# A change to a kernel

A Trainium2 kernel in raw Bass. Each change is traced through the code before it is run; then its result is given, and at the end why.

## The inputs

From the reference program:

~~~python
D_MODEL = 1024
BATCH = 1
SEQ = 256
DEPTH = 2
ATT_HEADS = 8
ATT_QK_DIM = 64
ATT_V_DIM = 2 * ATT_QK_DIM
ATT_QK_WIDTH = ATT_HEADS * 2 * ATT_QK_DIM
ATT_WIDTH = ATT_HEADS * ATT_V_DIM
Q_BLOCK = 128
ROPE_THETA = 10000.0
LAMBDA_STD = 0.1
CONV_WIDTH = D_MODEL
CONV_TAPS = 31
CONV_LN_EPS = 1e-5
RWKV_WIDTH = D_MODEL
RWKV_HEAD_DIM = 64
RWKV_HEADS = RWKV_WIDTH // RWKV_HEAD_DIM
DECAY_LORA = 64
AAA_LORA = 64
GATE_LORA = 128
RWKV_GN_EPS = 64e-5
ATT_IN = 2 * ATT_QK_WIDTH + ATT_WIDTH
CONV_IN = 2 * CONV_WIDTH
RWKV_IN = 3 * RWKV_WIDTH + DECAY_LORA + AAA_LORA + GATE_LORA
N_BRANCH = 3
GATE_IN = N_BRANCH * D_MODEL
C_IN = ATT_IN + CONV_IN + RWKV_IN + GATE_IN
PEER_HEADS = 8
PEER_TOPK = 16
N_KEYS = 128
N_EXPERTS = N_KEYS * N_KEYS
PEER_QUERY_DIM = 256
PEER_HALF = PEER_QUERY_DIM // 2
PEER_CHUNK = 128
NORM_EPS = 1e-6
MAX_POS_OFFSET = 4096
kernel_name = "hybrid_gated_diffattn_conformer_rwkv7_peer"
~~~

The reference program's inputs, by name, type and shape:

~~~text
x: float32 [1, 256, 1024]
c: float32 [1, 1024]
positions: int32 [1, 256]
w_ada: float32 [2, 1024, 6144]
b_ada: float32 [2, 6144]
norm1_g: float32 [2, 1024]
w_in: float32 [2, 1024, 11520]
lam_q1: float32 [2, 64]
lam_k1: float32 [2, 64]
lam_q2: float32 [2, 64]
lam_k2: float32 [2, 64]
att_head_g: float32 [2, 8, 128]
w_att_o: float32 [2, 1024, 1024]
conv_w: float32 [2, 31, 1024]
conv_b: float32 [2, 1024]
conv_ln_g: float32 [2, 1024]
conv_ln_b: float32 [2, 1024]
w_conv_o: float32 [2, 1024, 1024]
rwkv_mu: float32 [2, 3328]
rwkv_w0: float32 [2, 1024]
rwkv_w2: float32 [2, 64, 1024]
rwkv_a0: float32 [2, 1024]
rwkv_a2: float32 [2, 64, 1024]
rwkv_g2: float32 [2, 128, 1024]
rwkv_k_k: float32 [2, 1024]
rwkv_k_a: float32 [2, 1024]
rwkv_r_k: float32 [2, 16, 64]
rwkv_gn_g: float32 [2, 1024]
rwkv_gn_b: float32 [2, 1024]
w_rwkv_o: float32 [2, 1024, 1024]
w_out: float32 [2, 1024, 1024]
norm2_g: float32 [2, 1024]
peer_w_q: float32 [2, 1024, 2048]
peer_key1: float32 [2, 128, 128]
peer_key2: float32 [2, 128, 128]
peer_u: float32 [2, 16384, 1024]
peer_v: float32 [2, 16384, 1024]
final_g: float32 [1024]
~~~

## The kernel

This version passes the check below. Parts that the changes do not touch are left out, as marked.

~~~python
from contextlib import ExitStack
import concourse.bass as bass
from concourse import mybir
import numpy as np
P = 128
T = 256
D = 1024
KD = D // P
TT = T // P
DEPTH = 2
H = 8
RH = 16
HN = 64
TAPS = 31
KEYS = 128
EPS = 1e-6
LN_EPS = 1e-5
GN_EPS = 64e-5
DECAY = float(np.exp(-0.5))
N_ADA, N_GATE, N_O = 2 * D // T, 12, 4
GATES_IN_ATT, GATES_LATE = 6, 4
ADA = 0
# ... lines 23 to 36 stand in the diff
PAIRS = CHUNKS // 2
# ... lines 38 to 45 stand in the diff
                  ("ln_g", 8), ("ln_b", 8), ("mu", 26), ("w0", 8), ("a0", 8), ("k_k", 8), ("k_a", 8), ("r_k", 8),
                  ("gn_g", 8), ("gn_b", 8), ("lam", 256), ("lam_init", 2), ("keys", 256)):
    PRM[_name] = (_n, _n + _w)
    _n += _w
N_PRM = _n
CST = {}
_n = 0
for _name, _w in (("ident", 128), ("ones", 128), ("head_ones", 128), ("pair_mask", 512), ("merge_mask", 3 * 128), ("block_mask", 8),
                  ("causal", 256), ("iota", 128), ("scan_keep", 256), ("inv_freq", 1), ("eps", 3)):
# ... lines 55 to 70 left out
def gate_steps(c):
    for tt in range(TT):
# ... lines 73 to 105 left out
class Chain:
    def __init__(self, eng, sem):
        self.eng, self.sem, self.n = eng, sem, 0
    def join(self, ins):
        self.sent(ins)
        self.settle()
    def sent(self, ins):
        self.n += 1
        ins.then_inc(self.sem, 1)
    def settle(self):
        self.eng.wait_ge(self.sem, self.n)
def build(nc, stream, prm_dram, cst_dram, pos_dram, c_dram, fg_dram, x_dram, out_dram):
# ... lines 118 to 120 left out
    with ExitStack() as ctx:
# ... lines 122 to 128 left out
        ring = sb("ring", [P, SLOTS, BLK])
# ... lines 130 to 140 left out
        small = sb("small", [P, 256])
        route = sb("route", [P, 3, T])
        ps = ctx.enter_context(nc.psum_tensor("ps", [P, 8, 512], F32))
        def K(name):
            return cst[:, CST[name][0]:CST[name][1]]
        def V(name, i=None):
            a, b = PRM[name]
            return prm[:, a:b] if i is None else prm[:, a + i:a + i + 1]
        def view(off, *shape):
            n = int(np.prod(shape))
            ap = R[:, off:off + n]
            if len(shape) == 1:
                return ap
            names = "abcd"[:len(shape)]
            return ap.rearrange(f"p ({' '.join(names)}) -> p {' '.join(names)}", **{k: s for k, s in zip(names, shape)})
# ... lines 156 to 158 left out
        def hot_part(off, *shape):
            flat = hot[:, :, :, :].rearrange("p a b c -> p (a b c)")[:, off:off + int(np.prod(shape))]
            names = "abcd"[:len(shape)]
            return flat.rearrange(f"p ({' '.join(names)}) -> p {' '.join(names)}", **{k: s for k, s in zip(names, shape)})
        ident, ones, head_ones = K("ident"), K("ones"), K("head_ones")
        blk = [ring[:, s, :].rearrange("p (k m) -> p k m", k=KD) for s in range(SLOTS)]
        eps = [cst[:, CST["eps"][0] + i:CST["eps"][0] + i + 1] for i in range(3)]
        gates = view(0, 24, T)
        merged = view(6144, KD, T)
        rw = view(8192, 26, T)
        qk = view(14848, 8, 2, T)
        vtok = view(18944, TT, D)
        upad = view(20992, KD, T + TAPS - 1)
        cy = view(23280, KD, T)
        zraw = view(25328, 2, 2, T + 1)
        glu = view(26356, 2, T)
        ropet = view(26868, 2, 2, 2, T)
        sc = view(25328, 4, T)
# ... lines 177 to 185 stand in the diff
        kkT = view(0, KD, T)
        bonus, yT = view(0, KD, T), view(2048, KD, T)
        rv = view(8192 + 4096, KD, T)
        vt = view(8192, TT, D)
        bt = view(8192 + 2048, D)
        kt = view(8192 + 3072, D)
        Gm = ((view(14848, 4, 4, P), view(16896, 4, 4, P)),
              (view(12288, 4, 4, P), hot_part(0, 4, 4, P)))
        pre = (hot_part(0, HALF_MATS, P), view(2048, HALF_MATS, P))
# ... lines 195 to 201 left out
        rhs_u = hT[:, 4:6, :].rearrange("p a (b c) -> p (a b) c", c=HN)[:, 0:8, :]
        uu = hT[:, 6:8, :].rearrange("p a (b c) -> p (a b) c", c=HN)[:, 0:8, :]
        smid = view(32256, 4, HN)
# ... lines 205 to 208 left out
        cand = view(8704, TT, 16, 16)
        cwk = view(9216, TT, 16, 16)
        tv = view(9728, 2 * TT * H, 16)
        ti = view(10240, 2 * TT * H, 16)
        tif = view(10752, 2 * TT * H, 16)
        top = view(11264, TT * H, 16)
        seli = view(11520, TT * H, 16)
        ab = view(11776, 2, T)
        abf = view(12288, 2, T)
        i12 = view(12800, TT, 3, P)
# ... lines 219 to 227 left out
        u_hi, u_lo = peer("u_hi", 16384, U_DEEP, D), peer("u_lo", 19456, U_DEEP, D)
        h_hi, h_lo = peer("h_hi", 22528, KD, T), peer("h_lo", 24576, KD, T)
        act_s = view(26624, 4, T)
        v_hi, v_lo = peer("v_hi", 0, V_DEEP, D), peer("v_lo", 4096, V_DEEP, D)
        c_row, a_row = view(8192, ROWS_DEEP, T), view(9216, ROWS_DEEP, T)
        w_hi, w_lo = over(hot_at, "w_hi", 512, 2, T), over(hot_at, "w_lo", 1024, 2, T)
        gates_dram = nc.dram_tensor("gate_rows", (KEYS, P, T), F32, kind="Internal").ap()
        diag_dram = nc.dram_tensor("diag_blocks", (2, P // SUB, HALF_MATS, SUB, SUB), F32, kind="Internal").ap()
# ... lines 236 to 242 stand in the diff
        stag = sb("stag", [P, 2, 3, 16])
        zero = sb("zero", [P, P])
        landed = [sem(f"block_landed{s}") for s in range(SLOTS)]
        used = sem("block_used")
        ada_used = sem("late_ada_used")
        lora_used = sem("lora_used")
        bank_read = [sem(f"bank_read{b}") for b in range(4)]
# ... lines 250 to 252 left out
        names = ("squares", "sumsq", "root", "h_ready", "ada_sum", "zraw_read", "glu_ready", "rope_added", "scores",
                 "scores_read", "masked", "probs", "maps", "maps_T", "maps_T_copied", "att_out", "att_out_copied", "att_root", "att_recip", "att_sums", "att_normed", "ln_mm", "ln_root",
                 "lora_mm", "lora_read", "tok_T", "tok_T_copied", "pairs_mm", "pairs_masked", "z1_mm", "z1_copied", "ct_ready",
                 "dxy_mm", "dxy_added", "pre_mm", "pre_copied", "small_done", "expanded", "rhs_mm", "rhs_copied", "u_mm", "u_copied", "y_mm", "y_copied", "s_mm", "s_copied",
                 "key_mm", "key_read", "route_T", "route_copied", "hot_ready", "gates_mm", "gates_copied", "s_ready", "s_gelu",
                 "acc_ready", "red_mm", "kk_squares", "kk_sums", "kk_root", "kk_recip", "kk_spread", "bonus_mm", "pre_ready", "ar_ready", "gn_mm", "gn_root", "zeroed", "lam_sum", "lam_exp", "att_squares", "conv_act", "lora_act",
                 "gn_squares", "ln_squares", "bonus_prod", "rwkv_out", "merged_ready", "normed", "ln_affine", "decay_sums",
                 "decays", "centred", "top_shifted", "top_exp", "route_ready", "staged", "c_silu", "zh_hi", "zh_split", "kk_unit",
                 "zw_hi", "zw_lo", "half_stored", "rest_stored", "u_hi",
                 "u_lo", "v_hi", "v_lo", "w_raw", "w_hi", "w_split", "mixed", "h_split")
        S = {n: sem(n) for n in names}
# ... lines 264 to 268 left out
        diag_in = sem("diag_landed")
        small_out = sem("small_stored")
        small_in = sem("small_landed")
        act_out = [sem(f"act_stored{i}") for i in range(4)]
        cleared = [c_in, *diag_out, diag_in, small_out, small_in, ada_used, lora_used, *row_in, *act_out, *landed, used, *bank_read, pe_ch, act_ch, dve_ch, pool_ch, prm_in, stage, *S.values()]
        block = ctx.enter_context(nc.Block())
# ... lines 275 to 282 stand in the diff
                return MIX_O - Z + 2 * N_O + GATES_LATE + (n - OUT) // 2
            return MIX_O - Z + 4 * N_O + GATES_LATE + n - W_Q
        def taken(n):
            return n + 1 - sum(m <= n for m in ADA_LATE + (LORA,))
        def bank(n):
            return gi(n) % 4
        def bank_wait(eng, n):
            if gi(n) // 4:
                eng.wait_ge(bank_read[bank(n)], gi(n) // 4)
        def was_read(eng, n):
            eng.wait_ge(bank_read[bank(n)], gi(n) // 4 + 1)
        def pair(n):
            return ps[:, bank(n), :].rearrange("p (a t) -> p a t", a=2)
        def gate_tiles(n):
            i = n - Z_GATE if n < MIX_O else N_GATE - GATES_LATE + n - LATE_GATE
            return gates[:, 2 * i:2 * i + 2, :]
        def gate_block(u):
            return Z_GATE + u - 1 if 1 <= u <= GATES_IN_ATT else None
        def own_half(b):
            def one(s):
                return ps[:, b, s * P + s % 2 * HN:s * P + s % 2 * HN + HN]
            return bass.AP(one(0).tensor, one(0).offset, [one(0).ap[0], [2 * P, 2], [P + HN, 2], [1, HN]])
        class Stages:
            def __init__(self, eng):
                self.eng, self.k = eng, 0
            def meet(self):
                self.k += 1
                self.eng.drain().then_inc(stage, 1)
                self.eng.wait_ge(stage, 4 * self.k)
# ... lines 312 to 324 left out
        def _(sp):
            sp.dma_start(cst[:, :], cst_dram).then_inc(cst_in, 16)
            sp.dma_start(small[:, :].bitcast(I32), pos_dram).then_inc(cst_in, 16)
            sp.dma_start(fg[:, :], fg_dram).then_inc(cst_in, 16)
            sp.dma_start(xT[:, :, :], x_dram).then_inc(cst_in, 16)
            with sp.Fori(0, DEPTH) as l:
                sp.dma_start(prm[:, :], prm_dram[l]).then_inc(prm_in, 16)
                sp.dma_start(c_row1, c_dram).then_inc(c_in, 16)
                for n in range(SLOTS):
                    sp.dma_start(ring[:, n, :], stream[l * BLOCKS + n]).then_inc(landed[n], 16)
                with sp.Fori(1, MIX_O // SLOTS) as g:
                    for j in range(SLOTS):
                        sp.wait_ge(used, g * SLOTS + (j - SLOTS + 1))
                        sp.dma_start(ring[:, j, :], stream[l * BLOCKS + g * SLOTS + j]).then_inc(landed[j], 16)
                def emptied(n):
                    if n in ADA_LATE:
                        sp.wait_ge(ada_used, ADA_LATE.index(n) + 1)
                    elif n == LORA:
                        sp.wait_ge(lora_used, 1)
                    else:
                        sp.wait_ge(used, taken(n))
                def load(n):
                    sp.dma_start(ring[:, n % SLOTS, :], stream[l * BLOCKS + n]).then_inc(landed[n % SLOTS], 16)
# ... lines 348 to 357 left out
                for n in range(MIX_O // SLOTS * SLOTS, RELAY):
                    if n == MIX_O + 2:
                        sp.wait_ge(S["att_squares"], 1)
                        sp.dma_start(c_row2, c_dram).then_inc(c_in, 16)
# ... lines 362 to 380 left out
                sp.dma_start(c_row2, c_dram).then_inc(c_in, 16)
# ... lines 382 to 413 left out
        def _(pe):
            mm = nc.tensor.matmul
            def arrived(n):
                pe.wait_ge(landed[n % SLOTS], 16 * (n // SLOTS + 1))
            def project(n, src, token_major=False):
                arrived(n)
                bank_wait(pe, n)
                w, o = blk[n % SLOTS], pair(n)
                for a in range(2):
                    for k in range(KD):
                        if token_major:
                            ins = mm(o[:, a, :], src[:, k, a * P:(a + 1) * P], w[:, k, :], start=k == 0, stop=k == KD - 1)
                        else:
                            ins = mm(o[:, a, :], w[:, k, a * P:(a + 1) * P], src[:, k, :], start=k == 0, stop=k == KD - 1)
                ins.then_inc(used, 1)
            def project_split(n, token_major=False):
                pe.wait_ge(S["zw_lo"], n - Z + 1)
                bank_wait(pe, n)
                o, wh, wl = pair(n), zw_hi[:, (n - Z) % 3], zw_lo[:, n % SLOTS]
                for a in range(2):
                    cols = slice(a * P, (a + 1) * P)
# ... lines 435 to 440 left out
                ins.then_inc(used, 1)
# ... lines 442 to 451 left out
            with pe.Fori(0, DEPTH) as l:
                st = Stages(pe)
# ... lines 454 to 459 left out
                for u in range(8):
# ... lines 461 to 473 left out
                    for j in range(2):
                        for kt_ in range(tt + 1):
                            ins = nc.tensor.transpose(ps[:, 6 + j, T + kt_ * P:T + (kt_ + 1) * P],
                                                      at[:, j, kt_ * P:(kt_ + 1) * P], ident)
                    ins.then_inc(S["maps_T"], 1)
                    pe.wait_ge(S["maps_T_copied"], u + 1)
                    for j in range(2):
                        h = 2 * b + j
                        for kt_ in range(tt + 1):
                            ins = mm(ps[:, 4, T + j * P:T + (j + 1) * P], vtok[:, kt_, h * P:(h + 1) * P], atT[:, j, kt_, :],
                                     start=kt_ == 0, stop=kt_ == tt)
                    ins.then_inc(S["att_out"], 1)
                st.meet()
                total_sum(cy, 0)
                pe.wait_ge(S["att_squares"], 1)
                for h in range(H):
                    for tt in range(TT):
                        i = tt * H + h
                        ins = mm(ps[:, 4, i:i + 1], sqw[:, h, tt * P:(tt + 1) * P], ones[:, 0:1], start=True, stop=True)
                ins.then_inc(S["att_sums"], 1)
                project(MIX_O - 2, hT)
                pe.wait_ge(S["ln_squares"], 1)
                total_sum(csq, 1)
                pe.wait_ge(S["att_recip"], 1)
                for h in range(H):
                    for tt in range(TT):
                        i = tt * H + h
                        ins = mm(ps[:, 4 + h // 2, h % 2 * T + tt * P:h % 2 * T + (tt + 1) * P],
                                 small[:, 128 + i:129 + i].broadcast_to([P, P]), ident, start=True, stop=True)
# ... lines 503 to 553 stand in the diff
                for i in range(2 * HALF_MATS):
                    tt, p = i % 4 // 2, i // GRP * 2 + i % 2
                    hb = HN * (i // 4 % 2)
                    rows, toks = slice(hb, hb + HN), slice(tt * P, (tt + 1) * P)
                    if i >= HALF_MATS and i % 4 == 0:
                        pe.wait_ge(S["pre_copied"], i // 4 - 3)
# ... lines 560 to 565 stand in the diff
                for u in range(8):
                    if u >= 2:
                        pe.wait_ge(S["tok_T_copied"], u - 1)
                    src = rv if u < 4 else (Bh if u < 6 else Kh)
                    for q in range(4):
                        if u < 4:
                            tt, m = u // 2, (u % 2) * 4 + q
                        else:
                            tt, m = 0, (u % 2) * 4 + q
                        ins = nc.tensor.transpose(ps[:, 4 + u % 2, q * P:(q + 1) * P], src[:, m, tt * P:(tt + 1) * P], ident)
                    ins.then_inc(S["tok_T"], 1)
                project(LATE_GATE + 3, hT)
                pe.wait_ge(S["tok_T_copied"], 8)
                was_read(pe, LATE_GATE + 2)
                was_read(pe, LATE_GATE + 3)
                def pairs(g, *which):
                    for s in which if g < 4 else ():
                        tt, h = s // 4, 4 * g + s % 4
                        hb, p = HN * (h % 2), h // 2
                        rows, toks = slice(hb, hb + HN), slice(tt * P, (tt + 1) * P)
                        if g * GRP + s >= 4:
                            pe.wait_ge(S["pairs_masked"], g * GRP + s - 3)
                        rhs = AR[rows, p, tt, :, :].rearrange("p a b -> p (a b)")
                        mm(ps[:, s % 4, 0:T], Bh[rows, p, toks], rhs, start=True, stop=True)
                        mm(ps[:, s % 4, T:2 * T], Kh[rows, p, toks], rhs, start=True, stop=True).then_inc(S["pairs_mm"], 1)
                def gn_sums(g, src, b):
                    for a in range(2):
                        ins = mm(ps[:, b, a * T:(a + 1) * T], head_ones, src[:, a, :], start=True, stop=True)
# ... lines 594 to 747 left out
        def _(act):
            A = nc.scalar.activation
            def norm_root(count):
                A(sqx, xT[:, :, :], ACT.Square).then_inc(S["squares"], 1)
                act.wait_ge(S["sumsq"], count)
                A(rstd[:, :], ps[:, 4, 0:T], ACT.Sqrt, bias=eps[0], scale=1.0 / D).then_inc(S["root"], 1)
# ... lines 754 to 757 left out
            with act.Fori(0, DEPTH) as l:
                st, ch = Stages(act), Chain(act, act_ch)
# ... lines 760 to 763 left out
                A(small[:, 102:104], small[:, 100:102], ACT.Exp).then_inc(S["lam_exp"], 1)
                def block_hi(n):
# ... lines 766 to 768 left out
                    if n >= Z + 3:
                        act.wait_ge(used, n - 2)
                    A(zw_hi[:, (n - Z) % 3], blk[n % SLOTS], ACT.Copy).then_inc(S["zw_hi"], 1)
# ... lines 772 to 776 left out
                for n in range(Z, Z_GATE):
                    if not Z_QK <= n < Z_V:
                        act.wait_ge(used, n + 1)
                    if n < Z_RWKV:
# ... lines 781 to 783 left out
                        A(glu[:, i % 2, :], pair(n)[:, 1, :], ACT.Sigmoid).then_inc(S["glu_ready"], 1)
                    elif n < Z_QK:
# ... lines 786 to 788 left out
                        A(zraw[:, i % 2, :, 1:T + 1], pair(n), ACT.Copy).then_inc(bank_read[bank(n)], 1)
                    elif n >= Z_V:
                        i = n - Z_V
                        A(vtok[:, :, i * T:(i + 1) * T], pair(n), ACT.Copy).then_inc(bank_read[bank(n)], 1)
                    block_hi(n + 3)
                st.meet()
                def gate(n):
                    act.wait_ge(used, taken(n))
                    A(gate_tiles(n), pair(n), ACT.Sigmoid).then_inc(bank_read[bank(n)], 1)
                for u in range(8):
# ... lines 799 to 801 left out
                    for g4 in range(4):
                        ins = A(sc[:, g4, 0:nk], sc[:, g4, 0:nk], ACT.Exp, bias=small[:, g4:g4 + 1],
                                accum_out=small[:, 8 + g4:9 + g4])
# ... lines 805 to 810 left out
                    A(atT[:, :, 0:tt + 1, :], ps[:, 6:8, T:].rearrange("p j (k q) -> p j k q", k=2)[:, :, 0:tt + 1, :],
                      ACT.Copy).then_inc(S["maps_T_copied"], 1)
                    act.wait_ge(S["att_out"], u + 1)
                    A(ao[:, 2 * b:2 * b + 2, tt * P:(tt + 1) * P],
                      ps[:, 4, T:].rearrange("p (j q) -> p j q", j=2), ACT.Copy).then_inc(S["att_out_copied"], 1)
                st.meet()
# ... lines 817 to 852 stand in the diff
                for i in range(8):
                    act.wait_ge(S["pre_mm"], i + 1)
                    A(pre[i // 4][:, i % 4 * 4:i % 4 * 4 + 4, :], ps[:, i % 4, :].rearrange("p (s q) -> p s q", s=4), ACT.Copy)\
                        .then_inc(S["pre_copied"], 1)
                gate(LATE_GATE + 2)
                for u in range(8):
# ... lines 859 to 863 left out
                    A(dst, ps[:, 4 + u % 2, :], ACT.Copy).then_inc(S["tok_T_copied"], 1)
                gate(LATE_GATE + 3)
                def gn_square(g):
# ... lines 867 to 871 left out
                    A(gn_sq[g], yT[:, 2 * g:2 * g + 2, :], ACT.Square).then_inc(S["gn_squares"], 1)
                def gn_sqrt(g):
                    act.wait_ge(S["gn_mm"], 2 * g + 2)
                    A(gn_sq[g], ps[:, 5, :].rearrange("p (a t) -> p a t", a=2), ACT.Sqrt, bias=eps[2], scale=1.0 / HN).then_inc(S["gn_root"], 1)
                for g in range(4):
                    for lev in range(LEVELS):
                        for half in range(2):
                            act.wait_ge(S["z1_mm"], (g * LEVELS + lev) * 2 + half + 1)
                            A(Z1[:, half * 4:half * 4 + 4, :], ps[:, 4 + half, :].rearrange("p (s q) -> p s q", s=4), ACT.Copy)\
                                .then_inc(S["z1_copied"], 1)
                    for tt in range(TT):
# ... lines 883 to 886 left out
                        A(rhs_u[:, 0:4, :].rearrange("p (j a) i -> p j a i", a=2), own_half(6), ACT.Copy).then_inc(S["rhs_copied"], 1)
                        act.wait_ge(S["u_mm"], e + 1)
                        A(uu[:, 0:4, :].rearrange("p (j a) i -> p j a i", a=2), own_half(7), ACT.Copy).then_inc(S["u_copied"], 1)
                        act.wait_ge(S["y_mm"], e + 1)
                        A(yT[:, 2 * g:2 * g + 2, tt * P:(tt + 1) * P], ps[:, 6, 0:T].rearrange("p (s q) -> p s q", s=2),
                          ACT.Copy).then_inc(S["y_copied"], 1)
# ... lines 893 to 898 left out
                A(c_row2, c_row2, ACT.Silu).then_inc(S["c_silu"], 1)
                st.meet()
                norm_root(2)
                for h in range(H + 1):
                    if h < H:
                        n = W_Q + h
                        act.wait_ge(used, taken(n))
                        A(q2[:, 2 * h:2 * h + 2, :], pair(n), ACT.Copy).then_inc(bank_read[bank(n)], 1)
                    if h:
                        act.wait_ge(S["key_mm"], h)
                        A(scs[:, h - 1, :, :], ps[:, 4 + (h - 1) % 4, :].rearrange("p (a t) -> p a t", a=4), ACT.Copy).then_inc(S["key_read"], 1)
                def u_high(c):
# ... lines 911 to 914 left out
                    A(u_hi[:, c % U_DEEP, :], ring[:, n % SLOTS, (c % 2) * D:(c % 2 + 1) * D], ACT.Copy).then_inc(S["u_hi"], 1)
                def v_high(c):
# ... lines 917 to 920 left out
                    A(v_hi[:, c % V_DEEP, :], ring[:, n % SLOTS, (c % 2) * D:(c % 2 + 1) * D], ACT.Copy).then_inc(S["v_hi"], 1)
# ... lines 922 to 926 left out
                def gate_copy(s):
# ... lines 928 to 931 left out
                    A(C[:, :, t:t + 4], ps[:, 4 + s % 4, :].rearrange("p (t i) -> p i t", t=4), ACT.Copy).then_inc(S["gates_copied"], 1)
# ... lines 933 to 939 left out
                for c in range(CHUNKS):
# ... lines 941 to 948 left out
                    if c == TOP_AT:
                        act.wait_ge(S["top_shifted"], 1)
                        A(top, top, ACT.Exp).then_inc(S["top_exp"], 1)
# ... lines 952 to 963 left out
        def _(dve):
# ... lines 965 to 999 left out
            with dve.Fori(0, DEPTH) as l:
                st, ch = Stages(dve), Chain(dve, dve_ch)
# ... lines 1002 to 1005 left out
                vec.tensor_reduce(small[:, 100:102], prod, X, ALU.add).then_inc(S["lam_sum"], 1)
                dve.wait_ge(S["c_silu"], 1)
                with dve.Fori(0, N_ADA // SLOTS) as g:
                    for j in range(SLOTS):
# ... lines 1010 to 1013 left out
                        ins.then_inc(used, 1)
                    dve.wait_ge(used, g * SLOTS + SLOTS)
# ... lines 1016 to 1022 left out
                def late_ada(j):
                    n = ADA_LATE[j]
                    dve.wait_ge(landed[n % SLOTS], 16 * (n // SLOTS + 1))
                    if j:
                        dve.wait_ge(ada_used, j)
                    for a in range(2):
                        i = (2 * j + a) % 8
                        ins = vec.tensor_tensor_reduce(ada_prod2[:, a], ring[:, n % SLOTS, a * D:(a + 1) * D], c_row2, 1.0, 0.0, ALU.mult, ALU.add,
                                                       ada_acc[:, i:i + 1])
                    ins.then_inc(ada_used, 1)
                    if j % 4 == 3:
                        part = slice(16 + 2 * (j - 3), 24 + 2 * (j - 3))
                        dve.wait_ge(ada_used, j + 1)
                        vec.tensor_tensor(ada[:, part], ada_acc[:, :], V("b_ada")[:, part], ALU.add).then_inc(S["ada_sum"], 1)
                        dve.wait_ge(S["ada_sum"], 2 + j // 4 + 1)
                    if j in (3, 15):
                        w = j // 8
                        ch.join(vec.tensor_scalar(gate1[:, w, :], ada[:, 24 * w + 16:24 * w + 24], 1.0, None, ALU.add))
                    if j == 11:
                        ch.join(vec.scalar_tensor_tensor(gs[:, 1, :], ada[:, 32:40], 1.0, V("norm2_g"), ALU.add, ALU.mult))
                def block_lo(n):
                    if n < Z_GATE:
                        dve.wait_ge(S["zw_hi"], n - Z + 1)
# ... lines 1046 to 1049 left out
                vec.tensor_tensor(zh_lo[:, :, :], hT[:, :, :], zh_hi[:, :, :].bitcast(F32), ALU.subtract).then_inc(S["zh_split"], 1)
# ... lines 1051 to 1070 left out
                for i in range(8):
                    n = Z_CONV + i
                    dve.wait_ge(S["glu_ready"], i + 1)
                    vec.tensor_tensor(upad[:, i, TAPS - 1:], pair(n)[:, 0, :], glu[:, i % 2, :], ALU.mult)\
                        .then_inc(bank_read[bank(n)], 1)
# ... lines 1076 to 1095 left out
                def rope_add(i):
# ... lines 1097 to 1099 left out
                    vec.tensor_tensor(qk[:, i, 1, :], t[:, 0, 1, :], t[:, 1, 0, :], ALU.add).then_inc(S["rope_added"], 1)
                for i in range(8):
                    n = Z_QK + i
                    dve.wait_ge(used, n + 1)
# ... lines 1104 to 1106 left out
                    vec.tensor_tensor(ropet[:, i % 2, 1, :, :], pair(n), sin2[:, :, :], ALU.mult).then_inc(bank_read[bank(n)], 1)
# ... lines 1108 to 1120 left out
                for u in range(8):
# ... lines 1122 to 1131 left out
                    vec.tensor_reduce(small[:, 0:4], sc[:, :, 0:nk], X, ALU.max, negate=True).then_inc(S["masked"], 1)
# ... lines 1133 to 1135 left out
                    ch.join(vec.reciprocal(small[:, 12:16], small[:, 8:12]))
                    sl = small[:, 12:16].rearrange("p (a b) -> p a b", b=2)
                    ch.join(vec.tensor_scalar(sl[:, :, 1], sl[:, :, 1], small[:, 104:105], None, ALU.mult))
                    if u:
                        dve.wait_ge(S["maps_T"], u)
                    for j in range(2):
                        ins = vec.tensor_scalar(at[:, j, 0:nk], sc[:, 2 * j, 0:nk], small[:, 12 + 2 * j:13 + 2 * j], None, ALU.mult)
                    ch.join(ins)
                    for j in range(2):
                        ins = vec.scalar_tensor_tensor(at[:, j, 0:nk], sc[:, 2 * j + 1, 0:nk], small[:, 13 + 2 * j:14 + 2 * j],
                                                       at[:, j, 0:nk], ALU.mult, ALU.add)
                    ins.then_inc(S["maps"], 1)
                    taps(left - left // 2)
                st.meet()
                dve.wait_ge(S["ln_mm"], 1)
                for k in range(KD):
                    ins = vec.scalar_tensor_tensor(cy[:, k, :], ps[:, 2, 0:T], -1.0 / D, cy[:, k, :], ALU.mult, ALU.add)
                ch.join(ins)
                vec.tensor_tensor(csq, cy, cy, ALU.mult).then_inc(S["ln_squares"], 1)
                dve.wait_ge(S["att_root"], 1)
                vec.reciprocal(small[:, 128:144], small[:, 128:144]).then_inc(S["att_recip"], 1)
                dve.wait_ge(S["c_silu"], 2)
# ... lines 1158 to 1164 stand in the diff
                ch.join(vec.reciprocal(rstd[:, :], rstd[:, :]))
                for k in range(KD):
                    ins = vec.tensor_tensor(cy[:, k, :], cy[:, k, :], rstd[:, :], ALU.mult)
                ch.join(ins)
                for k in range(KD):
# ... lines 1170 to 1231 stand in the diff
                Ys, Xs = YX[:, 0, :, :], YX[:, 1, :, :]
                def substitute(i, first, last):
                    if first == 1:
                        if i:
                            dve.wait_ge(small_out, 16 * i)
                        ch.join(vec.memset(Ys, 0.0))
                        dve.wait_ge(diag_in, 16 * i + 16)
                        vec.memset(YX[:, 0, :, :].rearrange("p r c -> p (r c)")[:, 0::SUB + 1], 1.0)
                        ch.join(vec.tensor_copy(Ys[:, 0:1, 1:2], Ub[:, i, 0:1, 1:2]))
                    for c in range(max(first, 2), last):
                        prod = ytmp[:, 0:c * c].rearrange("p (k j) -> p k j", k=c)
                        column = Ub[:, i, 0:c, c].rearrange("p (o j) -> p o j", o=1).broadcast_to([P, c, c])
                        ch.join(vec.tensor_tensor(prod, Ys[:, 0:c, 0:c], column, ALU.mult))
                        ch.join(vec.tensor_reduce(Ys[:, 0:c, c], prod, X, ALU.add))
                    if last == SUB:
                        vec.tensor_copy(Xs, Ys.rearrange("p r c -> p c r")).then_inc(S["small_done"], 1)
                def mask_pairs(g, *which):
                    for s in which if g < 4 else ():
# ... lines 1250 to 1255 left out
                        vec.tensor_tensor(Gm[g % 2][s // 4][:, s % 4], ps[:, s % 4, :].rearrange("p (a q) -> p a q", a=4),
                                          K("pair_mask").rearrange("p (a q) -> p a q", a=4), ALU.mult).then_inc(S["pairs_masked"], 1)
# ... lines 1258 to 1265 left out
                def gn_scale(g):
# ... lines 1267 to 1272 left out
                    vec.tensor_tensor(y, y, gg[:, 2 * g:2 * g + 2, :], ALU.mult).then_inc(S["rwkv_out"], 1)
# ... lines 1274 to 1276 left out
                for g in range(4):
                    for lev in range(LEVELS):
                        for half in range(2):
# ... lines 1280 to 1285 left out
                            else:
                                vec.tensor_tensor(XY[:, hs, 1, :], XY[:, hs, 1, :], ps[:, half * 2, :].rearrange("p (s q) -> p s q", s=4),
                                                  ALU.add).then_inc(S["dxy_added"], 1)
# ... lines 1289 to 1317 left out
                for i, n in enumerate(RWKV_O):
                    t = sg[:, 2 * i:2 * i + 2, :]
                    dve.wait_ge(used, taken(n))
                    vec.tensor_tensor(t, pair(n), gates[:, 16 + 2 * i:18 + 2 * i, :], ALU.mult).then_inc(bank_read[bank(n)], 1)
# ... lines 1322 to 1326 left out
                for i, n in enumerate(W_OUT):
                    dve.wait_ge(used, taken(n))
# ... lines 1329 to 1331 left out
                    ins.then_inc(bank_read[bank(n)], 1)
# ... lines 1333 to 1338 left out
                vec.tensor_tensor(h_lo[:, :, :], hT[:, :, :], h_hi[:, :, :].bitcast(F32), ALU.subtract).then_inc(S["h_split"], 1)
                def u_low(c):
                    slot = (PEER + c // 2) % SLOTS
                    dve.wait_ge(S["u_hi"], c + 1)
                    vec.tensor_tensor(u_lo[:, c % U_DEEP, :], ring[:, slot, (c % 2) * D:(c % 2 + 1) * D],
                                      u_hi[:, c % U_DEEP, :].bitcast(F32), ALU.subtract).then_inc(S["u_lo"], 1)
                def v_low(c):
                    slot = (PEER + PAIRS + c // 2) % SLOTS
                    dve.wait_ge(S["v_hi"], c + 1)
                    vec.tensor_tensor(v_lo[:, c % V_DEEP, :], ring[:, slot, (c % 2) * D:(c % 2 + 1) * D],
                                      v_hi[:, c % V_DEEP, :].bitcast(F32), ALU.subtract).then_inc(S["v_lo"], 1)
# ... lines 1350 to 1400 left out
                vec.tensor_tensor(top, top, by_group(small[:, 40:56]), ALU.subtract).then_inc(S["top_shifted"], 1)
# ... lines 1402 to 1421 left out
                vec.tensor_tensor(i12[:, :, 2, :].rearrange("p t (h k) -> p t h k", h=H), top.rearrange("p (t h) k -> p t h k", t=TT),
                                  by_group(small[:, 56:72]).rearrange("p (t h) k -> p t h k", t=TT), ALU.mult).then_inc(S["route_ready"], 1)
# ... lines 1424 to 1439 left out
                def weigh(c):
# ... lines 1441 to 1448 left out
                    vec.tensor_tensor(w_lo[:, c % 2, :], w, w_hi[:, c % 2, :].bitcast(F32), ALU.subtract).then_inc(S["w_split"], 1)
# ... lines 1450 to 1477 left out
        def _(pool):
            gp = nc.gpsimd
            with pool.Fori(0, DEPTH) as l:
                st = Stages(pool)
# ... lines 1482 to 1514 left out
def lay_out(inputs):
# ... lines 1516 to 1522 left out
    cols = []
# ... lines 1524 to 1532 left out
    cols = np.concatenate(cols)
# ... lines 1534 to 1584 left out
~~~

## The check

Each version is built for the chip and then run in the instruction-level simulator with its race detector on. The run must end, and the outputs must be finite and agree with the reference within bounds. A version can fail by a data race, a semaphore race, a deadlock, NaN or inf, wrong values, a read of memory that it has not written, or a refusal by the build. The simulator fills memory that was never written with NaN and refuses most reads of bytes that still belong to an earlier tile. The race detector takes semaphore waits and drains, with what follows from them, as order. Queue order serves between TensorE's matmuls and transposes, except in the row-tile case below; on another engine it does not order a compute instruction's write after an earlier compute instruction's read, whatever the distance. It also counts as data races, when nothing orders them, two engines on one PSUM bank and 32-partition quadrant, reads included; two matmuls from different row tiles of one tiling mode into one bank and quadrant; and two Pool instructions in which different Q7 cores both read or both write the same 16 partitions, the cores being counted from each operand's start partition. A wait on an engine's compute instruction covers its earlier compute instructions. Most reads of SBUF or PSUM bytes last written under another tensor's name are refused, padding included.

## Change 1, to the kernel above

~~~diff
--- before.py
+++ after.py
@@ -23,14 +23,14 @@
 Z = ADA + N_ADA
 Z_CONV, Z_RWKV, Z_QK, Z_V, Z_GATE = Z, Z + 8, Z + 21, Z + 29, Z + 33
 MIX_O = Z_GATE + N_GATE - GATES_LATE
-ATT_O = tuple(MIX_O + 2 * i for i in range(N_O))
-CONV_O = tuple(MIX_O + 2 * N_O + 2 * i for i in range(N_O))
-LORA = MIX_O + 4 * N_O
-LATE_GATE = LORA + 1
+LORA = MIX_O + N_O
+ATT_O = tuple(MIX_O + 2 * i + (i >= 2) for i in range(N_O))
+CONV_O = tuple(MIX_O + 2 * N_O + 1 + 2 * i for i in range(N_O))
+LATE_GATE = MIX_O + 4 * N_O + 1
 OUT = LATE_GATE + GATES_LATE
 RWKV_O = tuple(OUT + 2 * i for i in range(N_O))
 W_OUT = tuple(OUT + 2 * N_O + 2 * i for i in range(N_O))
-ADA_LATE = tuple(MIX_O + 2 * j + 1 for j in range(2 * N_O)) + tuple(OUT + 2 * j + 1 for j in range(2 * N_O))
+ADA_LATE = tuple(n + 1 for n in ATT_O + CONV_O + RWKV_O + W_OUT)
 W_Q = OUT + 4 * N_O
 PEER = W_Q + H * 2 * P // T
 CHUNKS = KEYS
@@ -38,8 +38,7 @@
 BLOCKS = PEER + CHUNKS
 SLOTS = 4
 BLK = KD * T
-RELAY = OUT + SLOTS
-LORA_BANKS = ((4, 5, 6), (7, 0, 2))
+RELAY = OUT + 2
 PRM = {}
 _n = 0
 for _name, _w in (("b_ada", 48), ("norm1_g", 8), ("norm2_g", 8), ("att_g", 8), ("conv_w", TAPS * 8), ("conv_b", 8),
@@ -177,9 +176,10 @@
         at = view(26352, 2, T)
         atT = view(26864, 2, 2, P)
         sqw = view(28672, KD, T)
-        oT = view(14848, KD, T)
         ao = view(30720, KD, T)
-        csq = view(20992, KD, T)
+        csq = view(16896, KD, T)
+        conv_tmp = [view(31232 + 512 * i, 2, T) for i in range(3)] + [view(28672, 2, T)]
+        kk_sq, rkk = hot_part(0, KD, T), view(14848, KD, T)
         sg, Ls, ga, gg = view(14848, KD, T), view(16896, KD, T), view(18944, KD, T), view(20992, KD, T)
         AR = view(23040, KD, TT, 2, P)
         Bh, Kh = view(27136, KD, T), view(29184, KD, T)
@@ -236,7 +236,7 @@
         small_dram = nc.dram_tensor("small_inverses", (2, P // SUB, HALF_MATS, 2, SUB, SUB), F32, kind="Internal").ap()
         act_dram = nc.dram_tensor("act_rows", (KEYS, P, T), F32, kind="Internal").ap()
         c_row1 = view(4096, D)
-        c_row2 = view(18944, D)
+        c_row2 = view(27376, D)
         ada_prod2 = view(25328, 2, D)
         ada_prod = view(5120, 8, D)
         ada_acc = sb("ada_acc", [P, 8])
@@ -275,8 +275,8 @@
         def gi(n):
             if n < MIX_O:
                 return n - Z
-            if n < LORA:
-                return MIX_O - Z + (n - MIX_O) // 2
+            if n in ATT_O + CONV_O:
+                return MIX_O - Z + (ATT_O + CONV_O).index(n)
             if n < OUT:
                 return MIX_O - Z + 2 * N_O + n - LATE_GATE
             if n < W_Q:
@@ -503,51 +503,49 @@
                 ins.then_inc(S["red_mm"], 1)
                 project(MIX_O - 1, hT)
                 pe.wait_ge(S["att_normed"], 1)
-                for n in ATT_O:
+                lw = ring[:, LORA % SLOTS, :].rearrange("p (a m) -> p a m", a=2)
+                def lora(*tiles_):
+                    for k in tiles_:
+                        if k >= 2:
+                            pe.wait_ge(S["lora_read"], k - 1)
+                        cols, o = slice(k * P, (k + 1) * P), slice(k % 2 * T, (k % 2 + 1) * T)
+                        mm(ps[:, 4, o], lw[0:64, 0, cols], rw[0:64, 24, :], start=True, stop=True)
+                        mm(ps[:, 5, o], lw[64:128, 0, cols], rw[64:128, 24, :], start=True, stop=True)
+                        ins = mm(ps[:, 6, o], lw[:, 1, cols], rw[:, 25, :], start=True, stop=True)
+                        ins.then_inc(S["lora_mm"] if k < KD - 1 else lora_used, 1)
+                for i, n in enumerate(ATT_O):
                     if bank(n) == 2:
                         pe.wait_ge(S["ln_root"], 1)
-                    project(n, oT)
+                    if i == 2:
+                        arrived(LORA)
+                        pe.wait_ge(S["lora_act"], 1)
+                        lora(*range(4))
+                    if i == 3:
+                        lora(*range(4, KD))
+                    project(n, ao)
                 pe.wait_ge(S["conv_act"], 1)
-                for n in CONV_O:
-                    project(n, cy)
-                st.meet()
-                arrived(LORA)
-                lw = ring[:, LORA % SLOTS, :].rearrange("p (a m) -> p a m", a=2)
-                pe.wait_ge(S["lora_act"], 1)
-                for m in range(4):
-                    if m >= 2:
-                        pe.wait_ge(S["lora_read"], m - 1)
-                    w_b, a_b, g_b = LORA_BANKS[m % 2]
-                    for a in range(2):
-                        cols = slice((2 * m + a) * P, (2 * m + a + 1) * P)
-                        o = slice(a * T, (a + 1) * T)
-                        mm(ps[:, w_b, o], lw[0:64, 0, cols], rw[0:64, 24, :], start=True, stop=True)
-                        mm(ps[:, a_b, o], lw[64:128, 0, cols], rw[64:128, 24, :], start=True, stop=True)
-                        ins = mm(ps[:, g_b, o], lw[:, 1, cols], rw[:, 25, :], start=True, stop=True)
-                    ins.then_inc(S["lora_mm"] if m < 3 else lora_used, 1)
-                    if m == 1:
+                for i, n in enumerate(CONV_O):
+                    if i == 1:
                         pe.wait_ge(S["kk_squares"], 1)
                         for k in range(KD):
                             for tt in range(TT):
-                                i = 2 * (tt * KD + k)
-                                ins = mm(ps[:, 3, i:i + 2], yT[:, k, tt * P:(tt + 1) * P], head_ones[:, 0::HN], start=True, stop=True)
+                                j = 2 * (tt * KD + k)
+                                ins = mm(ps[:, 7, j:j + 2], kk_sq[:, k, tt * P:(tt + 1) * P], head_ones[:, 0::HN], start=True, stop=True)
                         ins.then_inc(S["kk_sums"], 1)
+                    if i == 3:
+                        pe.wait_ge(S["lora_read"], KD)
+                        pe.wait_ge(S["kk_recip"], 1)
+                        for k in range(KD):
+                            for tt in range(TT):
+                                for j in range(2):
+                                    q = 144 + 2 * (tt * KD + k) + j
+                                    ins = mm(ps[j * HN:(j + 1) * HN, 4 + k // 2, k % 2 * T + tt * P:k % 2 * T + (tt + 1) * P],
+                                             small[:, q:q + 1].broadcast_to([P, HN]), ident, start=True, stop=True)
+                        ins.then_inc(S["kk_spread"], 1)
+                    project(n, cy)
+                st.meet()
                 project(LATE_GATE, hT)
-                pe.wait_ge(S["lora_read"], 4)
-                pe.wait_ge(S["kk_recip"], 1)
-                for k in range(KD):
-                    for tt in range(TT):
-                        for j in range(2):
-                            i = 144 + 2 * (tt * KD + k) + j
-                            ins = mm(ps[j * HN:(j + 1) * HN, 4 + k // 2, k % 2 * T + tt * P:k % 2 * T + (tt + 1) * P],
-                                     small[:, i:i + 1].broadcast_to([P, HN]), ident, start=True, stop=True)
-                ins.then_inc(S["kk_spread"], 1)
                 project(LATE_GATE + 1, hT)
-                pe.wait_ge(S["bonus_prod"], 1)
-                pe.wait_ge(S["kk_unit"], 1)
-                for k in range(KD):
-                    ins = mm(ps[:, 4 + k // 2, k % 2 * T:(k % 2 + 1) * T], head_ones, yT[:, k, :], start=True, stop=True)
-                ins.then_inc(S["bonus_mm"], 1)
                 was_read(pe, LATE_GATE)
                 was_read(pe, LATE_GATE + 1)
                 pe.wait_ge(S["pre_ready"], 1)
@@ -560,6 +558,11 @@
                     ins = mm(ps[:, i // 4 % 4, i % 4 * P:(i % 4 + 1) * P], Bh[rows, p, toks], AR[rows, p, tt, 0, :], start=True, stop=True)
                     if i % 4 == 3:
                         ins.then_inc(S["pre_mm"], 1)
+                pe.wait_ge(S["kk_unit"], 1)
+                pe.wait_ge(S["bonus_prod"], 1)
+                for k in range(KD):
+                    ins = mm(ps[:, 4 + k // 2, k % 2 * T:(k % 2 + 1) * T], head_ones, rkk[:, k, :], start=True, stop=True)
+                ins.then_inc(S["bonus_mm"], 1)
                 pe.wait_ge(S["pre_copied"], 8)
                 project(LATE_GATE + 2, hT)
                 pe.wait_ge(S["ar_ready"], 1)
@@ -817,36 +820,34 @@
                 A(sqw, ao, ACT.Square).then_inc(S["att_squares"], 1)
                 act.wait_ge(c_in, 32)
                 A(c_row2, c_row2, ACT.Silu).then_inc(S["c_silu"], 1)
+                A(rw[0:64, 24, :], rw[0:64, 24, :], ACT.Tanh)
                 act.wait_ge(S["att_sums"], 1)
                 A(small[:, 128:144], ps[:, 4, 0:16], ACT.Sqrt, bias=eps[0], scale=1.0 / P).then_inc(S["att_root"], 1)
                 act.wait_ge(S["ln_mm"], 2)
                 A(rstd[:, :], ps[:, 2, T:2 * T], ACT.Sqrt, bias=eps[1], scale=1.0 / D).then_inc(S["ln_root"], 1)
                 gate(MIX_O - 2)
                 gate(MIX_O - 1)
+                A(rw[:, 25, :], rw[:, 25, :], ACT.Sigmoid).then_inc(S["lora_act"], 1)
                 act.wait_ge(S["ln_affine"], 1)
                 A(cy, cy, ACT.Silu).then_inc(S["conv_act"], 1)
-                st.meet()
-                A(rw[0:64, 24, :], rw[0:64, 24, :], ACT.Tanh)
-                A(rw[:, 25, :], rw[:, 25, :], ACT.Sigmoid).then_inc(S["lora_act"], 1)
-                for m in range(4):
-                    if m < 3:
-                        act.wait_ge(S["lora_mm"], m + 1)
+                for k in range(KD):
+                    if k < KD - 1:
+                        act.wait_ge(S["lora_mm"], k + 1)
                     else:
                         act.wait_ge(lora_used, 1)
-                    w_b, a_b, g_b = LORA_BANKS[m % 2]
-                    for a in range(2):
-                        k = 2 * m + a
-                        A(sg[:, k, :], ps[:, w_b, a * T:(a + 1) * T], ACT.Sigmoid, bias=V("w0", k))
-                        A(ga[:, k, :], ps[:, a_b, a * T:(a + 1) * T], ACT.Sigmoid, bias=V("a0", k))
-                    A(gg[:, 2 * m:2 * m + 2, :], ps[:, g_b, :].rearrange("p (a t) -> p a t", a=2), ACT.Copy)\
-                        .then_inc(S["lora_read"], 1)
+                    o = slice(k % 2 * T, (k % 2 + 1) * T)
+                    A(sg[:, k, :], ps[:, 4, o], ACT.Sigmoid, bias=V("w0", k))
+                    A(ga[:, k, :], ps[:, 5, o], ACT.Sigmoid, bias=V("a0", k))
+                    A(gg[:, k, :], ps[:, 6, o], ACT.Copy).then_inc(S["lora_read"], 1)
                 act.wait_ge(S["kk_sums"], 1)
-                A(small[:, 144:176], ps[:, 3, 0:32], ACT.Sqrt).then_inc(S["kk_root"], 1)
+                A(small[:, 144:176], ps[:, 7, 0:32], ACT.Sqrt).then_inc(S["kk_root"], 1)
+                st.meet()
                 act.wait_ge(S["decay_sums"], 1)
-                A(Bh, Ls, ACT.Exp, scale=DECAY)
-                for k in range(KD):
-                    A(AR[:, k, :, 1, :], Ls[:, k, :].rearrange("p (t q) -> p t q", t=TT), ACT.Exp, scale=-DECAY)
-                    A(AR[:, k, :, 0, :], sg[:, k, :].rearrange("p (t q) -> p t q", t=TT), ACT.Exp, scale=-DECAY)
+                by_tok = lambda b: b.rearrange("p k (t q) -> p (k t) q", t=TT)
+                AR2 = AR.rearrange("p k t a q -> p (k t) a q")
+                A(AR2[:, :, 0, :], by_tok(sg), ACT.Exp, scale=-DECAY).then_inc(S["decays"], 1)
+                A(Bh, Ls, ACT.Exp, scale=DECAY).then_inc(S["decays"], 1)
+                A(AR2[:, :, 1, :], by_tok(Ls), ACT.Exp, scale=-DECAY)
                 A(small[:, 64:72], small[:, 56:64], ACT.Exp, scale=-DECAY).then_inc(S["decays"], 1)
                 gate(LATE_GATE)
                 gate(LATE_GATE + 1)
@@ -1158,7 +1159,7 @@
                 late_ada(0)
                 dve.wait_ge(S["red_mm"], 1)
                 for h in range(H):
-                    ins = vec.scalar_tensor_tensor(oT[:, h, :], ao[:, h, :], small[:, 110 + h:111 + h],
+                    ins = vec.scalar_tensor_tensor(ao[:, h, :], ao[:, h, :], small[:, 110 + h:111 + h],
                                                    ps[:, 4 + h // 2, h % 2 * T:(h % 2 + 1) * T], ALU.mult, ALU.mult)
                 ins.then_inc(S["att_normed"], 1)
                 dve.wait_ge(S["ln_root"], 1)
@@ -1170,62 +1171,78 @@
                     ins = vec.tensor_scalar(cy[:, k, :], cy[:, k, :], V("ln_g", k), V("ln_b", k), ALU.mult, ALU.add)
                 ins.then_inc(S["ln_affine"], 1)
                 late_ada(1)
+                kk, rk, kv = rw[:, 8:16, :], rw[:, 0:8, :], rw[:, 16:24, :]
+                def lora_tiles(*tiles_):
+                    for k in tiles_:
+                        dve.wait_ge(S["lora_read"], k + 1)
+                        vec.tensor_tensor_scan(Ls[:, k, :], K("scan_keep"), sg[:, k, :], 0.0, ALU.mult, ALU.add)
+                        ins = vec.tensor_scalar(Kh[:, k, :], ga[:, k, :], 1.0, V("k_a", k), ALU.subtract, ALU.mult)
+                    ch.sent(ins)
+                def conv_merge(i):
+                    n, t = CONV_O[i], conv_tmp[i]
+                    dve.wait_ge(used, taken(n))
+                    vec.tensor_tensor(t, pair(n), gates[:, 8 + 2 * i:10 + 2 * i, :], ALU.mult).then_inc(bank_read[bank(n)], 1)
+                    was_read(dve, n)
+                    return vec.tensor_tensor(merged[:, 2 * i:2 * i + 2, :], merged[:, 2 * i:2 * i + 2, :], t, ALU.add)
                 for i, n in enumerate(ATT_O):
                     dve.wait_ge(used, taken(n))
                     vec.tensor_tensor(merged[:, 2 * i:2 * i + 2, :], pair(n), gates[:, 2 * i:2 * i + 2, :], ALU.mult)\
                         .then_inc(bank_read[bank(n)], 1)
-                    late_ada(2 + i)
+                    was_read(dve, n)
+                    for k in (2 * i, 2 * i + 1):
+                        ins = vec.tensor_scalar(kkT[:, k, :], kk[:, k, :], V("k_k", k), None, ALU.mult)
+                    ch.sent(ins)
+                    if i == 1:
+                        lora_tiles(*range(4))
+                        late_ada(2)
+                    if i == 2:
+                        late_ada(3)
+                ch.settle()
+                vec.tensor_tensor(kk_sq, kkT, kkT, ALU.mult).then_inc(S["kk_squares"], 1)
                 was_read(dve, MIX_O - 2)
                 was_read(dve, MIX_O - 1)
-                was_read(dve, ATT_O[3])
-                for i, n in enumerate(CONV_O):
-                    t = csq[:, 2 * i:2 * i + 2, :]
-                    dve.wait_ge(used, taken(n))
-                    vec.tensor_tensor(t, pair(n), gates[:, 8 + 2 * i:10 + 2 * i, :], ALU.mult).then_inc(bank_read[bank(n)], 1)
-                    was_read(dve, n)
-                    ins = vec.tensor_tensor(merged[:, 2 * i:2 * i + 2, :], merged[:, 2 * i:2 * i + 2, :], t, ALU.add)
-                    if i < 2:
-                        late_ada(6 + i)
-                ch.join(ins)
-                st.meet()
-                kk, rk, kv = rw[:, 8:16, :], rw[:, 0:8, :], rw[:, 16:24, :]
-                for k in range(KD):
-                    ins = vec.tensor_scalar(kkT[:, k, :], kk[:, k, :], V("k_k", k), None, ALU.mult)
-                ch.join(ins)
-                vec.tensor_tensor(yT, kkT, kkT, ALU.mult).then_inc(S["kk_squares"], 1)
-                for m in range(4):
-                    dve.wait_ge(S["lora_read"], m + 1)
-                    for k in (2 * m, 2 * m + 1):
-                        vec.tensor_tensor_scan(Ls[:, k, :], K("scan_keep"), sg[:, k, :], 0.0, ALU.mult, ALU.add)
-                        ins = vec.tensor_scalar(Kh[:, k, :], ga[:, k, :], 1.0, V("k_a", k), ALU.subtract, ALU.mult)
-                ch.join(ins)
+                lora_tiles(*range(4, KD))
+                late_ada(4)
+                conv_merge(0)
+                ch.settle()
                 Lt = Ls.rearrange("p k (t q) -> p (k t) q", t=TT)
                 mid = small[:, 16:32]
                 ch.join(vec.tensor_copy(mid, Lt[:, :, HN - 1]))
-                ch.join(vec.tensor_tensor(Lt, Lt, mid.rearrange("p (a o) -> p a o", o=1).broadcast_to([P, 16, P]), ALU.subtract))
+                ch.sent(vec.tensor_tensor(Lt, Lt, mid.rearrange("p (a o) -> p a o", o=1).broadcast_to([P, 16, P]), ALU.subtract))
+                late_ada(5)
+                ch.settle()
                 m2, end = mid.rearrange("p (k t) -> p k t", t=TT), Lt.rearrange("p (k t) q -> p k t q", t=TT)
                 vec.tensor_tensor(small[:, 56:64], end[:, :, 0, P - 1], m2[:, :, 1], ALU.add)
                 vec.tensor_tensor(sg, Ls, sg, ALU.subtract).then_inc(S["decay_sums"], 1)
-                ch.join(vec.scalar_tensor_tensor(kk, Kh, 1.0, kk, ALU.add, ALU.mult))
                 dve.wait_ge(S["kk_root"], 1)
                 ch.join(vec.tensor_scalar(small[:, 144:176], small[:, 144:176], 1e-12, None, ALU.max))
                 vec.reciprocal(small[:, 144:176], small[:, 144:176]).then_inc(S["kk_recip"], 1)
-                for k in range(KD):
-                    ins = vec.scalar_tensor_tensor(yT[:, k, :], rk[:, k, :], V("r_k", k), kk[:, k, :], ALU.mult, ALU.mult)
-                ins.then_inc(S["bonus_prod"], 1)
+                conv_merge(1)
+                late_ada(6)
+                ch.sent(vec.scalar_tensor_tensor(kk, Kh, 1.0, kk, ALU.add, ALU.mult))
+                conv_merge(2)
+                late_ada(7)
+                ch.sent(conv_merge(3))
+                ch.settle()
+                st.meet()
                 dve.wait_ge(S["kk_spread"], 1)
                 banks = ps[:, 4:8, :].rearrange("p b (a t) -> p (b a) t", a=2)
                 vec.tensor_tensor(kkT, kkT, banks, ALU.mult).then_inc(S["kk_unit"], 1)
                 dve.wait_ge(S["kk_unit"], 1)
-                ch.join(vec.tensor_tensor(ga, ga, kkT, ALU.mult))
+                ch.sent(vec.tensor_tensor(ga, ga, kkT, ALU.mult))
+                by_tok = lambda b: b.rearrange("p k (t q) -> p (k t) q", t=TT)
+                AR2 = AR.rearrange("p k t a q -> p (k t) a q")
                 dve.wait_ge(S["decays"], 1)
-                v4 = lambda b, k: b[:, k, :].rearrange("p (t q) -> p t q", t=TT)
-                for k in range(KD):
-                    ins = vec.scalar_tensor_tensor(AR[:, k, :, 0, :], AR[:, k, :, 0, :], -1.0, v4(kkT, k), ALU.mult, ALU.mult)
+                vec.scalar_tensor_tensor(AR2[:, :, 0, :], AR2[:, :, 0, :], -1.0, by_tok(kkT), ALU.mult, ALU.mult)
+                ch.settle()
+                dve.wait_ge(S["decays"], 2)
                 ch.join(vec.tensor_tensor(Kh, kk, Bh, ALU.mult))
                 vec.tensor_tensor(Bh, Bh, ga, ALU.mult).then_inc(S["pre_ready"], 1)
                 for k in range(KD):
-                    vec.tensor_tensor(AR[:, k, :, 1, :], AR[:, k, :, 1, :], v4(rk, k), ALU.mult)
+                    ins = vec.scalar_tensor_tensor(rkk[:, k, :], rk[:, k, :], V("r_k", k), kk[:, k, :], ALU.mult, ALU.mult)
+                ins.then_inc(S["bonus_prod"], 1)
+                dve.wait_ge(S["decays"], 3)
+                vec.tensor_tensor(AR2[:, :, 1, :], AR2[:, :, 1, :], by_tok(rk), ALU.mult)
                 dve.wait_ge(S["bonus_mm"], 1)
                 vec.tensor_tensor(bonus, banks, kv, ALU.mult).then_inc(S["ar_ready"], 1)
                 dve.wait_ge(S["ar_ready"], 1)
~~~

### Trace

1. Hunks in order.
- Constants: `LORA` moves between attention output blocks; `ATT_O`, `CONV_O`, `LATE_GATE`, `ADA_LATE`, `RELAY` are redefined; `LORA_BANKS` goes.
- Views: `oT` goes; `csq` moves to 16896; new `conv_tmp`, `kk_sq` (in `hot`), `rkk` (14848).
- `c_row2` moves from 18944 to 27376.
- `gi`: indexes `ATT_O + CONV_O`.
- PE: new `lora(k)` on banks 4, 5, 6, column half `k % 2`, inside the `ATT_O` loop; `kk_sums` goes to bank 7; `kk_spread` goes into the `CONV_O` loop; `st.meet()` moves later.
- PE: `bonus_mm` moves after the pre matmuls and reads `rkk`.
- ACT: Tanh and Sigmoid on `rw` move earlier; per-k lora reads of banks 4, 5, 6; `kk_root` from bank 7; `decays` gets three increments.
- DVE: normalises `ao` in place.
- DVE: `lora_tiles`, `conv_merge`, reordered `late_ada`, later `st.meet()`, `decays` waits 1, 2, 3.

2. Block numbers. `N_ADA` = 8, `Z` = 8, `Z_GATE` = 41, `MIX_O` = 49. New: `LORA` = 53, `ATT_O` = 49, 51, 54, 56, `CONV_O` = 58, 60, 62, 64, `LATE_GATE` = 66, `OUT` = 70. The old values were `LORA` = 65, `LATE_GATE` = 66, so `OUT` is unchanged. `ADA_LATE` starts 50, 52, 55, 57, 59, 61, 63, 65. Blocks 49 to 65 are each used once. `gi(ATT_O)` = 41..44, banks 1, 2, 3, 0; `gi(CONV_O)` = 45..48, banks 1, 2, 3, 0; `gi(66)` = 49. The sequence is continuous. `taken(54)` = 55 − 3 (50, 52, 53) = 52, and `taken(51)` = 52 − 1 = 51, so `used` counts on without a gap. The host layout in `lay_out` is left out.

3. First lora write against DVE's reads of banks 4 to 7. PE executes `pe.wait_ge(S["att_normed"], 1)` before the loop. That increment is on the last of DVE's eight normalisations, which covers the earlier reads. ACT's read of `ps[:, 4, 0:16]` is ordered by `att_root`, then `att_recip`, which PE waited for. This entry into the banks is ordered.

4. The two row-tile matmuls in `lora`. `lw[0:64, 0, cols]` writes bank 4 and `lw[64:128, 0, cols]` writes bank 5, for every k. Bank 4 sees only row tile 0 and bank 5 only row tile 64, so no bank gets two row tiles of that mode.

5. Lora banks, PE writes against ACT reads. PE, for tile k:
- `if k >= 2: pe.wait_ge(S["lora_read"], k - 1)`
- `o = slice(k % 2 * T, (k % 2 + 1) * T)`
- `mm(ps[:, 4, o], ...)`, `mm(ps[:, 5, o], ...)`, `mm(ps[:, 6, o], ...)`, increment `lora_mm` (`lora_used` for k = 7).

ACT, for tile k: `act.wait_ge(S["lora_mm"], k + 1)` (for k = 7 `act.wait_ge(lora_used, 1)`), then `A(sg[:, k, :], ps[:, 4, o], ...)`, `A(ga[:, k, :], ps[:, 5, o], ...)`, `A(gg[:, k, :], ps[:, 6, o], ACT.Copy).then_inc(S["lora_read"], 1)`.

`ps` is `[P, 8, 512]` fp32, so each index of dim 1 is one 2 KiB bank, and the halves 0:256 and 256:512 share it. All outputs have 128 columns of `lw`, so they cover all four quadrants.

Trips:
- k = 0: PE writes columns 0:256 of banks 4, 5, 6; `lora_mm` = 1.
- k = 1: no wait on PE; it writes columns 256:512 of the same banks. ACT's read of tile 0 needs only `lora_mm` ≥ 1.
- k = 2: PE waits `lora_read` ≥ 1 (tile 0 read) and writes columns 0:256. ACT then reads tile 1, columns 256:512, needing only `lora_mm` ≥ 2.
- k = 5: PE waits `lora_read` ≥ 4 (tile 3 read) and writes columns 256:512. ACT's read of tile 4 needs `lora_mm` ≥ 5 only.
- k = 7: PE waits `lora_read` ≥ 6; ACT's read of tile 6 needs `lora_mm` ≥ 7 only.

6. Is the k = 1 write ordered before ACT's tile-0 read by another path? ACT first waits `ln_affine` ≥ 1. That comes from DVE after `ln_root` and `red_mm`, both before `att_normed`, so it carries no knowledge of `lora`. ACT's `gate(MIX_O - 1)` waits on `project(48)`, also before `lora`. Nothing places PE's k = 1 matmuls before ACT's read, and PE has no wait that places them after it. For k = 2 the overlap is direct: both PE's write of tile 2 and ACT's read of tile 1 are released by the end of ACT's tile-0 copy, and neither waits on the other. The Trainium skill, "PSUM — Partial Sum Buffer", states that two engines on one bank and quadrant collide even at disjoint columns, and that guarding must go by bank and quadrant, not address. The check counts this as a data race. The removed code alternated `LORA_BANKS` (4, 5, 6) and (7, 0, 2), which is what made the `m - 1` wait sufficient. Finding: a PSUM bank conflict between PE and ACT on banks 4, 5, 6.

7. Could a deadlock come before it? PE at `i == 2` needs `arrived(53)` and `lora_act`. Block 53 uses slot 1 and needs block 49 emptied, `used` ≥ 50, given by `project(49)`. `lora_act` follows `gate(48)` on ACT. `project(51)` needs `ln_root` and block 51, slot 3, emptied by `project(47)`. Block 52 follows 48. The printed waits let PE reach `lora(0)`. The SP loop body is left out. Later: `project(54)` needs block 50 emptied by `late_ada(0)`, done early. `project(56)` needs block 52 emptied by `late_ada(1)`. Block 57 needs `lora_used`, given at k = 7, and DVE's `late_ada(3)` at `i == 2` waits for it. PE's `lora(4..7)` needs only ACT's reads, so no cycle appears there.

8. Moved buffers met before the lora step. `c_row2` spans 27376..28400. `atT` spans 26864..27376 and `sqw` starts at 28672, so neither overlaps. `ada_prod2` spans 25328..27376 and is adjacent. The DMA waits on `att_squares`, after the stage meet. `csq` at 16896..18944 lies over the second half of `qk`, which is dead after the meet. The in-place write of `ao` follows ACT's Square read through `att_squares`, `att_sums` and `red_mm`. All are ordered.

9. Tanh on `rw[0:64, 24, :]` has no increment, but the later Sigmoid's `lora_act` covers it as an earlier ACT instruction. Both follow the meets that end the writes of `rw`.

10. Later SBUF reuse. `Ls` overlays `csq`, which PE's `total_sum(csq, 1)` read before the lora matmuls that `lora_read` follows. `Kh` at 29184..31232 overlaps `ao` tiles 0 and 1 (30720..31232) at k = 6, 7. Those are written in `lora_tiles(4..7)`, after DVE waited for `used` of block 56, so PE's reads are done. `kkT` overlays `gates[0:8]`, written after `was_read(dve, n)`. `gg` overlays `upad`, dead after the meet. Bank 7's `kk_sums` is separate from 4 to 6, and `kk_spread` waits `lora_read` ≥ 8 and `kk_recip`. These close.

11. Weighing. No refusal shows in the new operands, and no earlier fault or deadlock was found in the printed lines. The unordered PE write and ACT read on banks 4, 5, 6 lack an ordering on every schedule, from k = 0 and 1 of layer 0 onward. The forecast is that the race detector stops the run there with a PSUM bank conflict.

Verdict before the run: it fails with a data race (chance of passing: 3 in 100).

### Result

The version failed with a data race.

~~~text
PsumBankConflict: PSUM bank conflict (core 0): Activation READ(ps) and the earlier PE WRITE(ps) both use PSUM bank 4, partitions 0-31, and nothing orders them: the earlier instruction is PE instruction #1916 and engine Activation is only synchronized with PE instructions through #1915.
Prior Instruction I-4413 :  PE Matmult out=[dt.float32@ps_set+2304:[[4096, 128], [1, 256]]] in=[dt.float32@region_set+14336:[[32768, 64], [1, 256]], dt.float32@ring_set+2176:[[8192, 64], [1, 128]]] start_tensor_calc=True stop_tensor_calc=True tile_size=(64, 128) tile_position=(0, 0) 
Current Instruction I-13151 : ACT Activation wait:S[lora_mm]>=1 out=[dt.float32@region_set+14848:[[32768, 128], [1, 256]]] in=[dt.float32@ps_set+2048:[[4096, 128], [1, 256]], dt.float32@prm_set+370:[[940, 128], [1, 1]], 1, 0] func=ActivationFunctionType.Sigmoid 
~~~

## Trying a fix

Steps 5 and 6 found this: PE #1916 is the k = 1 matmul at ps_set+2304, the other half of bank 4, while the Activation reads ps_set+2048 knowing only `lora_mm` >= 1. A repair must finish each tile's read before the next tile's write.

~~~diff
--- before.py
+++ after.py
@@ -507,6 +507,6 @@
                 def lora(*tiles_):
                     for k in tiles_:
-                        if k >= 2:
-                            pe.wait_ge(S["lora_read"], k - 1)
+                        if k >= 1:
+                            pe.wait_ge(S["lora_read"], k)
                         cols, o = slice(k * P, (k + 1) * P), slice(k % 2 * T, (k % 2 + 1) * T)
                         mm(ps[:, 4, o], lw[0:64, 0, cols], rw[0:64, 24, :], start=True, stop=True)
~~~

Tile k is now written after `lora_read` >= k, so the reads of banks 4, 5 and 6 for tile k - 1 are over; ACT needs only `lora_mm` >= k + 1, or `lora_used` for the last tile, so no cycle arises. Totals stay the same. The stricter wait brings little risk. A second fault could still show in the left-out lines around `RELAY`, the later load of `c_row2`, or the use of `hot` for `kk_sq`; the printed lines look ordered. Chance of passing: 80 in 100.

The patched version passed the check.

The run confirms that waiting for the previous tile's read clears the race; the patched version was not run on a chip. This cures the fault. It gives up the double-buffering: PE no longer writes tile k while ACT reads tile k - 1, and the column halves buy no overlap. "must finish each tile's read before the next tile's write" holds only while consecutive tiles share banks. The bank choice in `lora` and ACT's reads is another place.

## Why change 1 failed

The rule is printed in the check and in the Trainium skill, "PSUM — Partial Sum Buffer": two engines on one bank and quadrant collide, even at disjoint columns. Before the change, the two-back wait was enough because `LORA_BANKS` alternated whole banks.

A chip would be harmed whenever the two accesses overlap: that page reports `PSUM_COLLISION`, status 1004, and wrong read data (not run).

The trace in hindsight. Steps 5 and 6 decided it: the k = 1 write against ACT's tile-0 read is the pair in the message. The later overlaps listed (k = 2, 5, 7) are the same fault, and the patched wait closes them too.

Step 6 is false in "`ln_root` and `red_mm`, both before `att_normed`". Only `red_mm` is. DVE waits on `ln_root` after the `att_normed` increment. The conclusion stands, since `ln_root` follows `ln_mm`, which PE raises before `lora`.

Step 7 rested on the left-out SP loop, step 2 on `lay_out`, and step 9 on unprinted writes of `rw`. The result shows `lora` is reached, and the patched version's pass settles these in the simulator.

To carry over. When a change double-buffers matmul outputs that another engine reads, check that consecutive trips land in different PSUM banks or quadrants, or that each write waits for the previous trip's read. A wait two trips back does not protect two column halves of one bank.
